# A change to a kernel

A Trainium2 kernel in raw Bass. Each change is traced through the code before it is run; then its result is given, and at the end why.

## The inputs

From the reference program:

~~~python
D_MODEL = 1024
BATCH = 1
SEQ = 512
DEPTH = 2
DEC_BATCH = 8
DEC_SEQ = 4
PAST_LEN = 256
PAGE_SIZE = 128
N_EVEN = (DEPTH + 1) // 2
N_ODD = DEPTH // 2
RET_HEADS = 4
RET_DK = 128
RET_DV = 128
RET_CHUNK = 128
RET_THETA = 10000.0
SG_GROUPS = 4
SG_CH = 128
SG_CHUNK = 128
RET_W = RET_HEADS * RET_DK
SG_W = SG_GROUPS * SG_CH
EVEN_IN = 4 * RET_W + 2 * SG_W
EVEN_OUT = RET_HEADS * RET_DV + SG_W
NSA_HEADS = 16
NSA_KV = 4
HEAD_DIM = D_MODEL // NSA_HEADS
NSA_REP = NSA_HEADS // NSA_KV
NSA_Q_W = NSA_HEADS * HEAD_DIM
NSA_KV_W = 6 * NSA_KV * HEAD_DIM
ODD_IN = NSA_Q_W + NSA_KV_W + 3 * NSA_HEADS
CMP_LEN = 32
CMP_STRIDE = 16
SEL_BLK = 64
SEL_TOPK = 16
SEL_QBLK = 64
WINDOW = 512
WIN_BLK = 128
ROPE_DIM = HEAD_DIM // 4
ROPE_THETA = 500000.0
ATTN_SCALE = HEAD_DIM ** -0.5
D_FF = ((8 * D_MODEL // 3 + 127) // 128) * 128
CONV_W = 3
EPS = 1e-6
NEG = -1e30
FORCE = 1e9
kernel_name = 'retnet_gmlp_nsa_convffn_hybrid_step'
~~~

The reference program's inputs, by name, type and shape:

~~~text
x_prompt: float32 [1, 512, 1024]
x_sample: float32 [8, 4, 1024]
state_ret: float32 [1, 8, 4, 128, 128]
cache_cmp: float32 [1, 20, 128, 2, 4, 64]
cache_sel: float32 [1, 20, 128, 2, 4, 64]
state_win: float32 [1, 8, 256, 2, 4, 64]
state_ffn: float32 [2, 8, 2, 5632]
page_table: int32 [8, 2]
norm_mix_pre: float32 [2, 1024]
norm_mix_post: float32 [2, 1024]
norm_ffn_pre: float32 [2, 1024]
norm_ffn_post: float32 [2, 1024]
e_w_in: float32 [1, 1024, 3072]
e_w_out: float32 [1, 1024, 1024]
e_sg_ln_g: float32 [1, 512]
e_sg_ln_b: float32 [1, 512]
e_sg_w: float32 [1, 4, 128, 128]
e_sg_b: float32 [1, 4, 128]
o_w_in: float32 [1, 1024, 2608]
o_w_out: float32 [1, 1024, 1024]
o_pe_k: float32 [1, 32, 64]
o_pe_v: float32 [1, 32, 64]
o_phi_k: float32 [1, 32, 64, 64]
o_phi_v: float32 [1, 32, 64, 64]
f_w_in: float32 [2, 1024, 5632]
f_conv_w: float32 [2, 3, 5632]
f_conv_b: float32 [2, 5632]
f_w_out: float32 [2, 2816, 1024]
~~~

## The kernel

This version passes the check below. Parts that the changes do not touch are left out, as marked.

~~~python
from contextlib import ExitStack
import numpy as np
import concourse.bass as bass
from concourse import mybir
F32 = mybir.dt.float32
F32R = mybir.dt.float32r
ALU = mybir.AluOpType
ACT = mybir.ActivationFunctionType
AX_X = mybir.AxisListType.X
P = 128
D = 1024
DC = D // P
SEQ, DB, DS = 512, 8, 4
NS = DB * DS
T = NS + SEQ
TH = T // 2
TQ = T // 4
NT = 1 + SEQ // P
RH, DK = 4, 128
# ... lines 20 to 22 left out
PAST, PAGE = 256, 128
NPG = PAST // PAGE
KS = PAST + DS
# ... lines 26 to 31 stand in the diff
BIG = 3e38
UNIT = 2048
THETA_E = 1.0 / (10000.0 ** np.linspace(0.0, 1.0, DK // 2))
# ... lines 35 to 38 left out
def shape_constants():
    pos = np.concatenate([np.tile(PAST + np.arange(DS), DB), np.arange(SEQ)]).astype(np.float64)
# ... lines 41 to 67 left out
    c["same_s"] = same.astype(np.float64)
    c["row_of_s"] = (np.arange(DS)[:, None] == (s % DS)[None, :]).astype(np.float64)
# ... lines 70 to 113 left out
class Order:
    def __init__(self, eng, chain):
        self.eng, self.chain, self.count, self.last = eng, chain, {}, None
    def __call__(self, ins, sem=None):
        sem = self.chain if sem is None else sem
# ... lines 119 to 121 left out
    def wait(self):
        self.eng.wait_ge(*self.last)
def build_program(nc, a, o):
    with ExitStack() as ctx:
        sems = {}
        def sem(name):
            if name not in sems:
                sems[name] = ctx.enter_context(nc.semaphore(name))
            return sems[name]
        place = {"at": 16512}
        def sb(name, shape, dt=F32, at=None):
            size = int(np.prod(shape[1:])) * 4
            size = (size + 31) // 32 * 32
            off = place["at"] if at is None else at
            assert off + size <= nc.sbuf_usable_end, (name, off, size)
            t = nc.alloc_sbuf_tensor_at(name, shape, dt, offset=off)
            if at is None:
                place["at"] = off + size
            return t
# ... lines 141 to 149 left out
        kcs = sb("kcs", [P, DB, 2, NCS])
        vcs = sb("vcs", [2 * NCS, DB, P])
        pe_bias = sb("pe_bias", [P, 2])
        rq, rr = sb("rq", [P, TQ]), sb("rr", [P, TQ])
        R0 = place["at"]
        y = sb("y", [P, DC, T])
        aH, aL = sb("aH", [P, FH, T], F32R), sb("aL", [P, FH, T], F32R)
# ... lines 157 to 160 left out
        gated = sb("gated", [P, T])
# ... lines 162 to 165 left out
        sqf = [conv[:, 0, 0:T], conv[:, 1, 0:T]]
        sqm_t = sb("sqm", [P, 2, T], at=R0 + DC * T * 4)
        sqm = [sqm_t[:, 0, :], sqm_t[:, 1, :]]
        end_ffn = place["at"]
        place["at"] = R0
        qT, kT = sb("qT", [P, RH, T]), sb("kT", [P, RH, T])
        vN, svn = sb("vN", [P, NT, 512]), sb("svn", [P, NT, 512])
        silu_g, uT = sb("silu_g", [P, RH, T]), sb("uT", [P, RH, T])
        kN, qd, st = sb("kN", [P, RH, P]), sb("qd", [P, RH, P]), sb("st", [P, RH, P])
        decay, inner = sb("decay_sb", [P, RH, P]), sb("inner", [P, RH, P])
        sgb, wmT, sgw = sb("sgb", [P, 4, P]), sb("wmT", [P, 4, P]), sb("sgw", [P, 4, P])
        wmS = sb("wmS", [NS, 4, NS])
        cosE, sinE, swp = sb("cosE", [P, T]), sb("sinE", [P, T]), sb("swp", [P, T])
        qdec, qdecs = sb("qdec", [P, RH, P]), sb("qdecs", [P, RH, NS])
        kdec, batch_of = sb("kdec", [P, 8]), sb("batch_of_sb", [NS, DB])
        decs, same_s, row_of_s = sb("decs", [NS, RH, NS]), sb("same_sb", [NS, NS]), sb("row_sb", [4, NS])
        lng, lnb, lnt = sb("lng", [P, 512]), sb("lnb", [P, 512]), sb("lnt", [P, 512])
        tril = sb("tril", [P, P])
        lns = sb("lns", [P, 4, NT * 4])
        vB = sb("vB", [NS, DB, P])
        s0 = sb("s0", [P, DB, 2, P])
        place["at"] = R0
# ... lines 188 to 197 stand in the diff
        kcP, vcP, vcPt = sb("kcP", [P, 2, NCP]), sb("vcP", [NCP, 2, P]), sb("vcPt", [P, 2, NCP])
        qS = sb("qS", [P, DB, 2, 32])
        O1 = place["at"]
        phiK2, phiV2 = sb("phiK2", [P, CL, P]), sb("phiV2", [P, CL, P])
        cPT = sb("cPT", [P, 4, SEQ])
        place["at"] = O1
# ... lines 204 to 210 left out
        place["at"] = O1
        rowsb = sb("rowsb", [P, 2, 2, NPG, 512], at=R0)
        newb = sb("newb", [DS, 2, 2, 512])
        kTs = sb("kTs", [P, 2, 2, KS])
        mask_s, pair_of = sb("mask_s_sb", [P, KS]), sb("pair_of_sb", [P, 2, NCS])
        sms, prs, pTs = sb("sms", [P, 2, KS]), sb("prs", [P, 2, KS]), sb("pTs", [P, 2, 3, P])
        css, csm, cpb = sb("css", [P, DB, NCS]), sb("csm", [P, DB]), sb("cpb", [P, DB, 2, NCS])
        cpTs = sb("cpTs", [2 * NCS, DB, P])
# ... lines 219 to 223 left out
        yout = sb("yout", [P, NT, D], at=R0 + DC * T * 4 + 64)
        gemm = [ctx.enter_context(nc.psum_tensor(f"gemm{n}", [P, 2, 512], F32)) for n in range(2)]
        misc = ctx.enter_context(nc.psum_tensor("misc", [P, 4, 512], F32))
        b4, b5, b6, b7 = (misc[:, n, :] for n in range(4))
# ... lines 228 to 230 left out
        def by4(ap):
            return ap.rearrange("p (a b) -> p a b", a=4)
# ... lines 233 to 239 left out
        root_ready, rec_ready, rstd_ready = sem("root_ready"), sem("rec_ready"), sem("rstd_ready")
        x_ready, y_scaled = sem("x_ready"), sem("y_scaled")
        pe_c, act_c, dve_c, pool_c = sem("pe_chain"), sem("act_chain"), sem("dve_chain"), sem("pool_chain")
        loads = sem("first_loads")
# ... lines 244 to 251 stand in the diff
        ln_var, ln_root, svn_ready = sem("ln_var"), sem("ln_root"), sem("svn_ready")
        swapped, roped = sem("swapped"), sem("roped")
        k_turned, k_ready, in_done, in_ready, qd_ready = sem("k_turned"), sem("k_ready"), sem("in_done"), sem("in_ready"), sem("qd_ready")
# ... lines 255 to 282 left out
        RS = misc[:, 1:3, 0:TH]
        N_BAR = 4
        block = ctx.enter_context(nc.Block())
        def meet(eng, order, n):
            order(eng.drain(), phase)
            eng.wait_ge(phase, N_BAR * (n + 1))
# ... lines 289 to 295 left out
        def unit_source(u):
# ... lines 297 to 301 left out
            elif kind == "odd_in":
# ... lines 303 to 305 left out
            elif kind == "ffn_in":
# ... lines 307 to 323 left out
        for u in range(len(UNITS)):
            total[u % 2] += 16 * (2 if UNITS[u][0] == "ffn_in" else 1)
            landed.append(total[u % 2])
# ... lines 327 to 332 stand in the diff
                    sp.dma_start(dst, src).then_inc(raw_ready[u % 2], 16)
        @block.tensor
        def _(pe):
            order = Order(pe, pe_c)
            def turn(out, in_, sem_=None, k=P, base=0):
                ins = pe.transpose(out, in_, ident[base:base + k, base:base + k])
                if sem_ is not None:
                    order(ins, sem_)
                return ins
# ... lines 342 to 344 left out
            def feature_chunk(u, j, nk, xh, xl, fill=None):
# ... lines 346 to 348 left out
                for k in range(nk):
                    if fill is not None:
                        pe.wait_ge(h_ready, DC * fill + k + 1)
                    at = k * width + (j * P if width == 256 else 0)
                    wh, wl = wH[:, u % 2, at:at + P], wL[:, u % 2, at:at + P]
                    for part, (w, x) in enumerate(((wh, xh), (wh, xl), (wl, xh))):
                        for n in range(2):
                            ins = pe.matmul(gemm[c % 2][:, n, 0:TH], w, x[:, k, n * TH:(n + 1) * TH],
                                            start=(k == 0 and part == 0), stop=(k == nk - 1 and part == 2))
                order(ins, gemm_done)
            def token_chunk(u, t, width=256, fill=None):
# ... lines 360 to 362 left out
                for k in range(DC):
# ... lines 364 to 367 left out
                    for part, (x, w) in enumerate(((xh, wh), (xh, wl), (xl, wh))):
                        ins = pe.matmul(gemm[c % 2][:, 0, 0:width], x, w,
# ... lines 370 to 373 left out
            def square_sum(n, m, sq):
                pe.wait_ge(sq_ready, DC * n + m + 1)
                if m == 0 and n:
                    pe.wait_ge(root_ready, n)
                for q in range(4):
                    ins = pe.matmul(b4[32 * q:32 * q + 32, 0:TQ], mean_d[:, :], sq[m % 2][:, q * TQ:(q + 1) * TQ],
                                    start=(m == 0), stop=(m == DC - 1))
                order(ins, sq_used)
            def spread_rstd(n):
                pe.wait_ge(rec_ready, n + 1)
                for q in range(4):
                    ins = pe.matmul(misc[:, 1 + q // 2, (q % 2) * TQ:(q % 2 + 1) * TQ], spread[:, q, :], rr[:, :],
                                    start=True, stop=True)
                order(ins, rstd_ready)
            pe.wait_ge(loads, LOADS)
            pe.wait_ge(consts, 3)
            for dc in range(DC):
                if dc >= 2:
                    pe.wait_ge(xt_ready, dc - 1)
                for t in range(4):
                    turn(misc[:, dc % 2, t * P:(t + 1) * P], xin[:, t + 1, dc * P:(dc + 1) * P])
# ... lines 395 to 437 stand in the diff
                lo, hi = chunk_cols(c)
                pe.wait_ge(roped, 8)
                if c:
                    pe.wait_ge(k_ready, c)
                for h in range(RH):
                    turn(b4[:, h * P:(h + 1) * P], kT[:, h, lo:hi], k_turned if h == RH - 1 else None)
                if c:
                    pe.wait_ge(in_ready, c)
                for h in range(RH):
                    ins = pe.matmul(b5[:, h * P:(h + 1) * P], kT[:, h, lo:hi], qT[:, h, lo:hi], start=True, stop=True)
# ... lines 448 to 460 left out
                for h in range(RH):
                    ins = pe.matmul(b7[:, h * P:(h + 1) * P], kN[:, h, :], vN[:, c + 1, h * P:(h + 1) * P], start=True, stop=True)
                order(ins, st_done)
            def retention_sample():
                pe.wait_ge(k_ready, 4)
                for h in range(RH):
                    turn(b4[0:NS, h * P:(h + 1) * P], kT[:, h, 0:NS], k_turned if h == RH - 1 else None)
                pe.wait_ge(in_ready, 4)
                for h in range(RH):
                    ins = pe.matmul(b5[0:NS, h * NS:(h + 1) * NS], kT[:, h, 0:NS], qT[:, h, 0:NS], start=True, stop=True)
# ... lines 471 to 476 left out
                for h in range(RH):
# ... lines 478 to 487 left out
                    if h:
                        pe.wait_ge(s0_ready, h)
# ... lines 490 to 505 stand in the diff
                if UNITS[u][3] == 5:
                    for t in range(NT):
                        token_chunk(u, t)
# ... lines 509 to 514 stand in the diff
                    retention(n - 8)
            retention_sample()
            pe.wait_ge(s0_ready, RH)
            pe.wait_ge(o_ev, 5)
            for h in range(RH):
                pe.wait_ge(hsq, h + 1)
                for n in range(2):
                    ins = pe.matmul(misc[32 * h:32 * h + 32, n, 0:TH], mean_k[:, :], swp[:, n * TH:(n + 1) * TH],
# ... lines 523 to 525 left out
            for h in range(RH):
                if h:
                    pe.wait_ge(ret_ready, h)
                for n in range(2):
                    ins = pe.matmul(misc[:, 2 + n, 0:TH], spread[:, h, :], kT[:, 1, n * TH:(n + 1) * TH], start=True, stop=True)
                order(ins, hspread)
            pe.wait_ge(svn_ready, 1)
            for c in range(NT):
                if c >= 2:
                    pe.wait_ge(mix_ready, c - 1)
                for g in range(4):
                    if c == 0:
                        ins = pe.matmul(misc[:, 0, g * NS:(g + 1) * NS], svn[0:NS, 0, g * P:(g + 1) * P], wmS[:, g, :], start=True, stop=True)
                    else:
                        ins = pe.matmul(misc[:, c % 2, g * P:(g + 1) * P], svn[:, c, g * P:(g + 1) * P], wmT[:, g, :], start=True, stop=True)
                order(ins, mixed)
            meet(pe, order, 1)
            def project_out(first, fill, n):
                for i in range(4):
                    unit(first + i)
                    for j in range(2):
                        feature_chunk(first + i, j, DC, hH, hL, fill if i == j == 0 else None)
                        if 2 * i + j:
                            square_sum(n, 2 * i + j - 1, sqm)
                square_sum(n, DC - 1, sqm)
                spread_rstd(n)
# ... lines 552 to 746 left out
            for m in finish_turn:
                pe.wait_ge(x_ready, DC * (FINAL_POST + 1))
                for half in range(2):
# ... lines 750 to 753 left out
                    for z, t in enumerate(tiles):
                        w = NS if t == 0 else P
                        turn(misc[0:w, n % 2, z * P:(z + 1) * P],
                             xT[:, m, tile_start(t):tile_start(t) + w], out_turned if z == len(tiles) - 1 else None)
        @block.scalar
        def _(act):
            order = Order(act, act_c)
            def activate(out, in_, func, sem_=None, **kw):
                order(act.activation(out, in_, func, **kw), sem_)
            def split_hi(u):
# ... lines 764 to 768 left out
                activate(unit_view(wH, u), unit_view(raw, u), ACT.Copy, hi_ready)
# ... lines 770 to 773 left out
            def root(n):
# ... lines 775 to 777 left out
                activate(rq[:, :], b4[:, 0:TQ], ACT.Sqrt, root_ready, bias=eps[:, 0:1])
            def fill_hi(fill, k, src):
                if k == 0 and fill:
                    act.wait_ge(gemm_done, FIRST_CHUNK[FILL_AFTER[fill]])
                activate(hH[:, k, :], src, ACT.Copy, h_hi)
            def norm_fill(pf, fill):
                for k in range(DC):
                    act.wait_ge(ht_ready, DC * pf + k + 1)
                    fill_hi(fill, k, y[:, k, :])
            def chunk_ready(c):
                act.wait_ge(gemm_done, c + 1)
                return gemm[c % 2]
            split_hi(0)
# ... lines 791 to 822 stand in the diff
                what = UNITS[u][2]
                for j in range(UNITS[u][3]):
                    c = FIRST_CHUNK[u] + j
                    if what < 4:
# ... lines 827 to 830 left out
                        activate(halves(swp[0:64, :]), ps[64:128, :, 0:TH], ACT.Copy)
                        activate(halves(swp[64:128, :]), ps[0:64, :, 0:TH], ACT.Copy, swapped)
                    elif what in (6, 7):
                        activate(halves(silu_g[:, 2 * (what - 6) + j, :]), chunk_ready(c)[:, :, 0:TH], ACT.Silu, evacuated[c % 2])
                    elif what in (8, 9):
                        activate(halves(uT[:, 2 * (what - 8) + j, :]), chunk_ready(c)[:, :, 0:TH], ACT.Copy, evacuated[c % 2])
                if n == 1:
                    act.wait_ge(ln_var, 1)
                    activate(lns[:, 2, :], lns[:, 1, :], ACT.Sqrt, ln_root, bias=eps[:, 0:1], scale=1.0 / P)
# ... lines 840 to 846 left out
            activate(halves(kT[:, 0, :]), misc[:, 0:2, 0:TH], ACT.Sqrt, hroot, bias=eps[:, 0:1])
            for k in range(DC):
                if k < 4:
                    act.wait_ge(ret_ready, k + 1)
                elif k == 4:
                    act.wait_ge(mix_ready, NT)
                fill_hi(1, k, qT[:, k, :] if k < 4 else uT[:, k - 4, :])
            meet(act, order, 1)
            def project_out(first, n):
                for i in range(4):
                    split_hi(first + i + 1)
                    for j in range(2):
                        c, m = FIRST_CHUNK[first + i] + j, 2 * i + j
                        activate(halves(y[:, m, :]), chunk_ready(c)[:, :, 0:TH], ACT.Copy, evacuated[c % 2])
# ... lines 861 to 1030 left out
            order.wait()
# ... lines 1032 to 1037 left out
            for n in range(2 * DC):
# ... lines 1039 to 1043 left out
                else:
                    activate(yout[:, 2:5, m * P:(m + 1) * P], misc[:, 1, 0:3 * P].rearrange("p (t f) -> p t f", t=3), ACT.Copy, out_ev)
        @block.vector
        def _(dve):
# ... lines 1048 to 1053 left out
            def rec(n):
                dve.wait_ge(root_ready, n + 1)
                if n:
                    dve.wait_ge(rstd_ready, n)
                order(dve.reciprocal(rr[:, :], rq[:, :]), rec_ready)
                dve.wait_ge(rstd_ready, n + 1)
# ... lines 1060 to 1062 left out
            def norm_fill(n, fill):
                rec(n)
                for k in range(DC + 1):
                    if k < DC:
                        order(dve.scalar_tensor_tensor(halves(y[:, k, :]), halves(xT[:, k, :]), gains[:, k, NORM_GAIN[n]:NORM_GAIN[n] + 1],
                                                       RS, ALU.mult, ALU.mult), ht_ready)
                    if k:
                        fill_lo(fill, k - 1, y[:, k - 1, :])
            def residual(n):
                rec(n)
                for k in range(DC + 1):
                    if k < DC:
                        order(dve.scalar_tensor_tensor(halves(y[:, k, :]), halves(y[:, k, :]), gains[:, k, NORM_GAIN[n]:NORM_GAIN[n] + 1],
                                                       RS, ALU.mult, ALU.mult), y_scaled)
# ... lines 1077 to 1079 left out
                order.wait()
            dve.wait_ge(xt_turned, DC)
            order(dve.tensor_copy(xT[:, :, 0:NS], misc[:, 2, 0:DC * NS].rearrange("p (c t) -> p c t", c=DC)), gain_ready)
# ... lines 1083 to 1097 stand in the diff
                order.wait()
                order(dve.tensor_reduce(lns[:, 3, :], allx, AX_X, ALU.add))
                order.wait()
                order(dve.tensor_scalar(lns[:, 0, :], lns[:, 3, :], -1.0 / P, None, ALU.mult))
                order.wait()
                order(dve.tensor_tensor(allx, allx, per_group(0), ALU.add))
                for t in range(NT):
                    order.wait()
                    order(dve.tensor_tensor(lnt[:, :], svn[:, t, :], svn[:, t, :], ALU.mult))
                    order.wait()
                    order(dve.tensor_reduce(lns[:, 1, 4 * t:4 * t + 4], by4(lnt[:, :]), AX_X, ALU.add),
# ... lines 1109 to 1111 left out
                order.wait()
                order(dve.tensor_tensor(allx, allx, per_group(3), ALU.mult))
                for op, vec in ((ALU.mult, lng), (ALU.add, lnb)):
                    order.wait()
                    order(dve.tensor_tensor(svn[:, :, :], svn[:, :, :], vec[:, :].unsqueeze(1).to_broadcast([P, NT, 512]), op),
                          svn_ready if vec is lnb else None)
            def rope(c, what, j):
# ... lines 1119 to 1122 left out
                order(dve.scalar_tensor_tensor(halves(dst[:, h, :]), gemm[c % 2][:, :, 0:TH], scale, halves(cosE[:, :]),
                                               ALU.mult, ALU.mult), evacuated[c % 2])
                order(dve.scalar_tensor_tensor(swp[:, :], swp[:, :], scale, sinE[:, :], ALU.mult, ALU.mult))
                order.wait()
                order(dve.tensor_tensor(dst[:, h, :], dst[:, h, :], swp[:, :], ALU.add), roped)
            def retention(c):
# ... lines 1129 to 1132 left out
                order(dve.tensor_tensor(kN[:, :, :], by4(b4), kdec[:, 0:4].unsqueeze(2).to_broadcast([P, 4, P]), ALU.mult), k_ready)
                order(dve.tensor_tensor(qd[:, :, :], qT[:, :, lo:hi], qdec[:, :, :], ALU.mult), qd_ready)
                dve.wait_ge(in_done, c + 1)
                order(dve.tensor_tensor(inner[:, :, :], by4(b5), decay[:, :, :], ALU.mult), in_ready)
                dve.wait_ge(o_done, c + 1)
                order(dve.tensor_copy(qT[:, :, lo:hi], by4(b6)), o_ev)
                dve.wait_ge(st_done, c + 1)
                if c == 0:
                    order(dve.tensor_copy(st[:, :, :], by4(b7)), st_ready)
                else:
                    for h in range(RH):
                        order(dve.scalar_tensor_tensor(st[:, h, :], st[:, h, :], float(GAMMA[h] ** P), b7[:, h * P:(h + 1) * P],
                                                       ALU.mult, ALU.add), st_ready if h == RH - 1 else None)
            def retention_sample():
                dve.wait_ge(k_turned, 5)
                order(dve.tensor_tensor(kN[0:NS, :, :], by4(b4[0:NS, :]), kdec[0:NS, 4:8].unsqueeze(2).to_broadcast([NS, 4, P]), ALU.mult), k_ready)
                order(dve.tensor_tensor(qd[:, :, 0:NS], qT[:, :, 0:NS], qdecs[:, :, :], ALU.mult), qd_ready)
                dve.wait_ge(in_done, 5)
                order(dve.tensor_tensor(inner[0:NS, :, 0:NS], b5[0:NS, 0:4 * NS].rearrange("p (h i) -> p h i", h=4), decs[:, :, :], ALU.mult), in_ready)
                for h in range(RH):
                    if h:
                        dve.wait_ge(s0_done, h)
                    order(dve.tensor_tensor(vB[:, :, :], vN[0:NS, 0, h * P:(h + 1) * P].unsqueeze(1).to_broadcast([NS, DB, P]),
                                            batch_of[:, :].unsqueeze(2).to_broadcast([NS, DB, P]), ALU.mult), vb_ready)
                    dve.wait_ge(s0_done, h + 1)
                    for bb, bank in enumerate((b7, b4)):
                        part = s0[:, 4 * bb:4 * bb + 4, h % 2, :]
                        order(dve.scalar_tensor_tensor(part, part, float(GAMMA[h] ** DS), by4(bank), ALU.mult, ALU.add),
# ... lines 1161 to 1163 left out
            for n in range(12):
# ... lines 1165 to 1167 left out
                for j in range(UNITS[u][3]):
# ... lines 1169 to 1171 left out
                    elif what in (4, 5, 10, 11):
                        dve.wait_ge(gemm_done, c + 1)
                        dst = vN if what < 6 else svn
# ... lines 1175 to 1180 stand in the diff
            dve.wait_ge(hroot, 1)
            order(dve.reciprocal(kT[:, 1, :], kT[:, 0, :]), hrec)
            for h in range(RH):
                dve.wait_ge(hspread, h + 1)
                order(dve.tensor_tensor(halves(qT[:, h, :]), halves(qT[:, h, :]), misc[:, 2:4, 0:TH], ALU.mult))
                order.wait()
                order(dve.tensor_tensor(qT[:, h, :], qT[:, h, :], silu_g[:, h, :], ALU.mult), ret_ready)
            for c in range(NT):
# ... lines 1189 to 1191 left out
                ps = misc[:, c % 2, 0:4 * w].rearrange("p (g i) -> p g i", g=4)
                if c:
                    order(dve.tensor_tensor(kT[:, :, 0:P], ps, sgb[:, :, :], ALU.add))
                else:
                    for g in range(4):
                        order(dve.tensor_tensor(kT[:, g, 0:NS].rearrange("p (b i) -> p b i", b=DB), ps[:, g, :].rearrange("p (b i) -> p b i", b=DB),
                                                sgb[:, g, 0:DS].unsqueeze(1).to_broadcast([P, DB, DS]), ALU.add))
                order.wait()
                order(dve.tensor_tensor(uT[:, :, cols], uT[:, :, cols], kT[:, :, 0:w], ALU.mult), mix_ready)
                order.wait()
            for k in range(DC):
                fill_lo(1, k, qT[:, k, :] if k < 4 else uT[:, k - 4, :])
            meet(dve, order, 1)
# ... lines 1205 to 1207 left out
            def ffn(layer):
                first = F0 if layer == 0 else F1
                for half in range(2):
                    for i in range(FH):
                        u, e = first + half * (FH + DC) + i, (2 * layer + half) * FH + i
                        U = up[e % 2]
                        for j in range(2):
                            w = rows_t[:, i, 32 * (2 * j + half):32 * (2 * j + half) + 32]
                            dve.wait_ge(tap0, 2 * e + j + 1)
                            order(dve.scalar_tensor_tensor(conv[:, j, :], U[:, j, 1:1 + CW], w[:, 17:18], conv[:, j, :], ALU.mult, ALU.add))
                            order.wait()
# ... lines 1219 to 1244 left out
            order.wait()
            meet(dve, order, 2)
            for n in range(11):
# ... lines 1248 to 1250 left out
                if what in (4, 6, 8, 0, 1, 2, 3):
# ... lines 1252 to 1264 left out
                    order.wait()
                    order(dve.tensor_tensor(x1, ta, tb, ALU.subtract))
                    order(dve.tensor_tensor(x2, tc, td, ALU.add), o_ropes)
                    order.wait()
            order(dve.memset(qS[:, :, :, :], 0.0))
            dve.wait_ge(qs_turned, 1)
            order.wait()
# ... lines 1272 to 1275 left out
            def mask(n):
# ... lines 1277 to 1283 left out
                if n % 8 == 0:
# ... lines 1285 to 1290 left out
                    order.wait()
                    order(dve.tensor_reduce(cmx[:, :], cs[:, :, :], AX_X, ALU.max))
                    order.wait()
                    order(dve.tensor_tensor(cs[:, :, :], cs[:, :, :], cmx[:, :].unsqueeze(2).to_broadcast([P, R, NCP]), ALU.subtract), c_sub)
            def scale(n):
# ... lines 1296 to 1300 left out
                order.wait()
                gate = gN[:, qt + 1, (br + 1) * 16 + g * R + r:(br + 1) * 16 + g * R + r + 1]
                order(dve.tensor_scalar(pr[:, n % 2, 0:keys], pr[:, n % 2, 0:keys], rscale[:, n % 2:n % 2 + 1], gate, ALU.mult, ALU.mult), scaled)
                if n % 8 == 0:
                    dve.wait_ge(c_exped, n // 8 + 1)
                    order(dve.tensor_reduce(crs[:, 0, :], cs[:, :, :], AX_X, ALU.add))
                    order.wait()
                    order(dve.tensor_tensor(cs[:, :, :], cs[:, :, :], cvalid[:, qt, :].unsqueeze(1).to_broadcast([P, R, NCP]), ALU.mult))
                    order(dve.reciprocal(crs[:, 1, :], crs[:, 0, :]))
                    order.wait()
                    order(dve.tensor_tensor(crs[:, 0, :], crs[:, 1, :], gN[:, qt + 1, g * R:(g + 1) * R], ALU.mult))
                    order.wait()
# ... lines 1313 to 1345 left out
            order.wait()
# ... lines 1347 to 1349 left out
            order.wait()
            order(dve.reciprocal(rsc[:, :, 2], rss[:, :, 2]))
            order.wait()
            dve.wait_ge(gs_in, GS_LOADS)
            order(dve.tensor_tensor(rsc[:, :, 2], rsc[:, :, 2], gS[:, :, 0], ALU.mult))
            order.wait()
            order(dve.tensor_tensor(css[:, :, :], css[:, :, :], rsc[:, :, 2].unsqueeze(2).to_broadcast([P, DB, NCS]), ALU.mult))
            order.wait()
            for j in range(2):
                order(dve.tensor_tensor(cpb[:, :, j, :], css[:, :, :], pair_of[:, j, :].unsqueeze(1).to_broadcast([P, DB, NCS]), ALU.mult),
                      z_ready if j else None)
            for b in range(DB):
                for br in range(2):
# ... lines 1363 to 1366 left out
                    order(dve.tensor_tensor_reduce(sms[:, br, :], gemm[0][:, br, 0:KS], mask_s[:, :], -SCALE, BIG, ALU.add, ALU.min,
                                                   nms[:, b, br:br + 1]), s_masked)
                for br in range(2):
# ... lines 1370 to 1372 left out
                    order.wait()
                    order(dve.tensor_scalar(prs[:, br, :], prs[:, br, :], rsc[:, b, br:br + 1], gS[:, b, br + 1:br + 2], ALU.mult, ALU.mult), s_scaled)
            dve.wait_ge(o_hi, 17)
            order(dve.tensor_tensor(hL[:, :, 0:NS], oSt[:, :, :], hH[:, :, 0:NS].bitcast(F32), ALU.subtract), o_lo)
            meet(dve, order, 5)
            project_out(O_OUT)
            residual(5)
            norm_fill(6, 4)
# ... lines 1381 to 1383 left out
        def _(pool):
# ... lines 1385 to 1389 left out
                             (gin[4:6, :], a["norm_ffn_pre"]), (gin[6:8, :], a["norm_ffn_post"])):
                pool.dma_start(dst, src).then_inc(loads, 16)
# ... lines 1392 to 1414 stand in the diff
                             (kdec[:, :], a["kdecay"]), (batch_of[:, :], a["batch_of"]), (same_s[:, :], a["same_s"]), (row_of_s[:, :], a["row_of_s"]),
                             (tril[:, :], a["tril_t"]), (cosE[:, :], a["cos_even"]), (sinE[:, :], a["sin_even"]),
                             (sgw[:, :, :], a["e_sg_w"][0].rearrange("g i j -> i g j")),
                             (sgb[:, :, :], by4(a["e_sg_b"].rearrange("n g i -> n (g i)").to_broadcast([P, 4 * P]))),
                             (lng[:, :], a["e_sg_ln_g"].to_broadcast([P, 512])), (lnb[:, :], a["e_sg_ln_b"].to_broadcast([P, 512]))):
                pool.dma_start(dst, src).then_inc(e_in, 16)
# ... lines 1421 to 1436 left out
            meet(pool, order, 1)
            def ffn(layer):
# ... lines 1439 to 1443 left out
                order.wait()
# ... lines 1445 to 1482 left out
            order.wait()
            for phi, name in ((phiK2, "o_phi_k"), (phiV2, "o_phi_v")):
                for g in range(2):
                    pool.dma_start(phi[64 * g:64 * g + 64, :, 64 * g:64 * g + 64], a[name][0].rearrange("l d e -> d l e")).then_inc(o_in, 16)
            win_out = o["win_sample"][0].rearrange("b s z g d -> b s (z g d)")
            pool.dma_start(win_out[:, 0:PAST, :], a["state_win"][0].rearrange("b s z g d -> b s (z g d)")).then_inc(rows_out_done, 16)
            pool.wait_ge(o_ropes, 7)
            for br, name in enumerate(("cmp_rows", "sel_rows", "win")):
# ... lines 1491 to 1495 left out
                else:
                    for b in range(DB):
                        pool.dma_start(win_out[b, PAST:KS, :], kvN[DS * b:DS * (b + 1), 0, 512 * br:512 * br + 512]).then_inc(rows_out_done, 16)
# ... lines 1499 to 1504 left out
            meet(pool, order, 3)
            for dst, src in ((causal[:, :], a["causal"]), (cmask[:, :, :], by4(a["cmp_mask"])), (cvalid[:, :, :], by4(a["cmp_valid"]))):
# ... lines 1507 to 1510 left out
            meet(pool, order, 4)
            order(pool.memset(gS[:, :, :], 0.0))
            order.wait()
            for g in range(G):
                for r in range(R):
                    at = 32 * g + DS * r
                    pool.dma_start(gS[at:at + DS, :, :], scratch.rearrange("(b n) h e -> n h b e", b=DB)[:, g * R + r, :, :]).then_inc(gs_in, 16)
            for dst, src in ((mask_s[:, :], a["mask_s"]), (pair_of[:, :, :], a["pair_of"].rearrange("p (j m) -> p j m", j=2))):
                pool.dma_start(dst, src).then_inc(gs_in, 16)
            for b in range(DB):
                if b >= 2:
                    pool.wait_ge(os_done, b - 1)
                for pg in range(NPG):
                    page = pool.value_load(a["page_table"][b:b + 1, pg:pg + 1], min_val=0, max_val=N_POOL - 1)
                    pool.dma_start(rowsb[:, b % 2, 0, pg, :], a["cache_sel"][0, page].rearrange("t z g d -> t (z g d)")).then_inc(row_in[b % 2], 16)
                pool.dma_start(rowsb[:, b % 2, 1, :, :], a["state_win"][0, b].rearrange("(q t) z g d -> t q (z g d)", q=NPG)).then_inc(row_in[b % 2], 16)
                pool.dma_start(newb[:, b % 2, :, :], kvN[DS * b:DS * (b + 1), 0, 512:1536].rearrange("s (e w) -> s e w", e=2)).then_inc(row_in[b % 2], 16)
            meet(pool, order, 5)
            ffn(1)
            pool.wait_ge(out_ev, 2 * DC)
            pool.dma_start(o["y_sample"].rearrange("b s d -> (b s) d"), yout[0:NS, 0, :]).then_inc(out_stored, 16)
            pool.dma_start(o["y_prompt"][0].rearrange("(t p) d -> p t d", p=P), yout[:, 1:NT, :]).then_inc(out_stored, 16)
# ... lines 1533 to 1539 stand in the diff
ODD_LOADS = 16 * 6
BIN_LOADS = 16 * 3
ROWS_OUT = 16 * (1 + 3 + 2 + DB)
# ... lines 1543 to 1569 left out
~~~

## The check

Each version is built for the chip and then run in the instruction-level simulator with its race detector on. The run must end, and the outputs must be finite and agree with the reference within bounds. A version can fail by a data race, a semaphore race, a deadlock, NaN or inf, wrong values, a read of memory that it has not written, or a refusal by the build. The simulator fills memory that was never written with NaN and refuses most reads of bytes that still belong to an earlier tile. The race detector takes semaphore waits and drains, with what follows from them, as order. Queue order serves between TensorE's matmuls and transposes, except in the row-tile case below; on another engine it does not order a compute instruction's write after an earlier compute instruction's read, whatever the distance. It also counts as data races, when nothing orders them, two engines on one PSUM bank and 32-partition quadrant, reads included; two matmuls from different row tiles of one tiling mode into one bank and quadrant; and two Pool instructions in which different Q7 cores both read or both write the same 16 partitions, the cores being counted from each operand's start partition. A wait on an engine's compute instruction covers its earlier compute instructions. Most reads of SBUF or PSUM bytes last written under another tensor's name are refused, padding included.

## Change 1, to the kernel above

~~~diff
--- before.py
+++ after.py
@@ -26,6 +26,7 @@
 NCP = (SEQ - 32) // 16 + 1
 NCS = (PAST + DS - 32) // 16 + 1
 CL = 32
+NBLK = (2 * DB + 1) * NCS
 EPS = 1e-6
 SCALE = HD ** -0.5
 NEG = -1e30
@@ -188,10 +189,10 @@
         xin = sb("xin", [P, NT, D])
         gin = sb("gin", [8, D])
         phiK, phiV = sb("phiK", [P, CL, P]), sb("phiV", [P, CL, P])
-        cT = sb("cT", [P, 2, DB, PAST])
-        pages = sb("pages", [P, 4, 256])
-        peT, pe_in = sb("peT", [P, 2, CL]), sb("pe_in", [CL, 2, P])
-        vct = sb("vct", [P, DB, 2, NCS])
+        cT = sb("cT", [P, 2, 2 * DB + 1, PAST])
+        pages = sb("pages", [P, 4, 512])
+        pe_in = sb("pe_in", [CL, 2, P])
+        vct = sb("vct", [P, DB, 2, NCS], at=R0 + (DC + 2) * T * 4)
         place["at"] = R0
         qN, kvN, gN = sb("qN", [P, NT, D]), sb("kvN", [P, NT, 3 * 512]), sb("gN", [P, NT, 48])
         cosO, sinO, rt = sb("cosO", [P, NT, 8]), sb("sinO", [P, NT, 8]), sb("rt", [P, 4, NT * 32])
@@ -244,8 +245,8 @@
         consts = sem("consts_set")
         xt_turned, xt_ready, gain_turned, gain_ready = sem("xt_turned"), sem("xt_ready"), sem("gain_turned"), sem("gain_ready")
         phi_in, page_in = sem("phi_in"), [sem(f"page_in{n}") for n in range(4)]
-        page_turned, page_ev = sem("page_turned"), sem("page_ev")
-        pe_turned, pe_ev, bias_done, bias_ev = sem("pe_turned"), sem("pe_ev"), sem("bias_done"), sem("bias_ev")
+        page_turned, page_ev, pe_in_land = sem("page_turned"), sem("page_ev"), sem("pe_in_land")
+        pe_clear, phi_clear, pe_turned, pe_ev, bias_ev = sem("pe_clear"), sem("phi_clear"), sem("pe_turned"), sem("pe_ev"), sem("bias_ev")
         cmp_done, cmp_ev, vct_turned, vct_ev = sem("cmp_done"), sem("cmp_ev"), sem("vct_turned"), sem("vct_ev")
         e_in = sem("e_in")
         gate_turned, gate_ready, gates_s, gates_sev = sem("gate_turned"), sem("gate_ready"), sem("gates_s"), sem("gates_sev")
@@ -327,6 +328,12 @@
         @block.sync
         def _(sp):
             for u in range(LAST_UNIT):
+                if u == 2:
+                    sp.wait_ge(phi_clear, 2)
+                    for z, phi in enumerate((phiK, phiV)):
+                        name = ("o_phi_k", "o_phi_v")[z]
+                        for g in range(2):
+                            sp.dma_start(phi[64 * g:64 * g + 64, :, 64 * g:64 * g + 64], a[name][0].rearrange("l d e -> d l e")).then_inc(phi_in, 16)
                 if u >= 2:
                     sp.wait_ge(lo_ready, u - 1)
                 for dst, src in unit_source(u):
@@ -395,43 +402,40 @@
                 turn(misc[:, 2, dc * NS:(dc + 1) * NS], xin[0:NS, 0, dc * P:(dc + 1) * P], xt_turned, k=NS)
             for dc in range(DC):
                 turn(misc[:, 3, dc * 8:(dc + 1) * 8], gin[:, dc * P:(dc + 1) * P], gain_turned if dc == DC - 1 else None, k=8)
+            pe.wait_ge(gain_ready, 2)
+            pe.wait_ge(pe_in_land, 64)
+            for z in range(2):
+                turn(misc[:, 0, 32 * z:32 * z + CL], pe_in[:, z, :], pe_turned, k=CL)
+            for n in range(DB * NPG):
+                bank = (n + 1) % 4
+                pe.wait_ge(page_in[n % 4], 16 * (n // 4 + 1))
+                if n >= 4:
+                    pe.wait_ge(page_ev, n - 3)
+                elif n == 3:
+                    pe.wait_ge(pe_ev, 1)
+                for zj in range(4):
+                    turn(misc[:, bank, zj * P:(zj + 1) * P], pages[:, n % 4, zj * P:(zj + 1) * P], page_turned if zj == 3 else None)
+            pe.wait_ge(page_ev, DB * NPG)
+            pe.wait_ge(pe_clear, 1)
             pe.wait_ge(phi_in, PHI_LOADS)
-            pe.wait_ge(gain_ready, 2)
             for z in range(2):
-                turn(b7[:, 32 * z:32 * z + CL], pe_in[:, z, :], pe_turned, k=CL)
-            pe.wait_ge(pe_ev, 1)
-            for z in range(2):
-                for l in range(CL):
-                    ins = pe.matmul(b7[:, 128 + z:129 + z], (phiK, phiV)[z][:, l, :], peT[:, z, l:l + 1],
-                                    start=(l == 0), stop=(l == CL - 1))
-                order(ins, bias_done)
-            pe.wait_ge(bias_ev, 1)
-            for z in range(2):
-                for b in range(DB):
-                    for pg in range(NPG):
-                        n = (z * DB + b) * NPG + pg
-                        pe.wait_ge(page_in[n % 4], 16 * (n // 4 + 1))
-                        if n >= 2:
-                            pe.wait_ge(page_ev, n - 1)
-                        for j in range(2):
-                            turn(misc[:, n % 2, j * P:(j + 1) * P], pages[:, n % 4, j * P:(j + 1) * P],
-                                 page_turned if j else None)
-                pe.wait_ge(page_ev, (z + 1) * DB * NPG)
                 if z:
                     pe.wait_ge(cmp_ev, 1)
                 for l in range(CL):
-                    ins = pe.matmul(b7[:, 0:2 * DB * NCS], (phiK, phiV)[z][:, l, :],
-                                    cT[:, :, :, :].rearrange("p j b t -> p (j b) t")[:, :, l:l + 16 * (NCS - 1) + 1:16],
-                                    start=(l == 0), stop=(l == CL - 1))
-                order(ins, cmp_done)
+                    ins = pe.matmul(b7[:, 0:NBLK], (phiK, phiV)[z][:, l, :],
+                                    cT[:, z, :, l:l + 16 * (NCS - 1) + 1:16], start=(l == 0), stop=(l == CL - 1))
+                    if l == CL - 1:
+                        order(ins, cmp_done)
+                    elif z == 0 and l % 3 == 2 and l // 3 < DC:
+                        square_sum(0, l // 3, sqm)
+                    elif z == 1 and l == 2:
+                        spread_rstd(0)
             pe.wait_ge(cmp_ev, 2)
             for b in range(DB):
-                turn(misc[0:2 * NCS, b // 4, (b % 4) * P:(b % 4 + 1) * P], vct[:, b, :, :].rearrange("p j m -> p (j m)"),
+                turn(gemm[1][0:2 * NCS, b // 4, (b % 4) * P:(b % 4 + 1) * P], vct[:, b, :, :].rearrange("p j m -> p (j m)"),
                      vct_turned if b == DB - 1 else None)
+            pe.wait_ge(vct_ev, 1)
             meet(pe, order, 0)
-            for m in range(DC):
-                square_sum(0, m, sqm)
-            spread_rstd(0)
             def chunk_cols(c):
                 return (NS + P * c, NS + P * (c + 1))
             def retention(c):
@@ -490,16 +494,16 @@
                     for bb, bank in enumerate((b7, b4)):
                         ins = pe.matmul(bank, kN[0:NS, h, :], vB[:, 4 * bb:4 * bb + 4, :], start=True, stop=True)
                     order(ins, s0_done)
-            pe.wait_ge(e_in, E_LOADS)
-            for g in range(4):
-                turn(b7[:, g * P:(g + 1) * P], sgw[:, g, :], gate_turned if g == 3 else None)
-            pe.wait_ge(gate_ready, 1)
-            pe.wait_ge(rstd_ready, 1)
+            def gate_weights():
+                pe.wait_ge(e_in, E_LOADS)
+                for g in range(4):
+                    turn(b7[:, g * P:(g + 1) * P], sgw[:, g, :], gate_turned if g == 3 else None)
+                pe.wait_ge(gate_ready, 1)
+                for g in range(4):
+                    ins = pe.matmul(b5[0:NS, g * NS:(g + 1) * NS], row_of_s[:, :],
+                                    wmT[0:4, g, 0:4].unsqueeze(1).to_broadcast([4, DB, 4]), start=True, stop=True)
+                order(ins, gates_s)
             pe.wait_ge(h_ready, DC)
-            for g in range(4):
-                ins = pe.matmul(b5[0:NS, g * NS:(g + 1) * NS], row_of_s[:, :],
-                                wmT[0:4, g, 0:4].unsqueeze(1).to_broadcast([4, DB, 4]), start=True, stop=True)
-            order(ins, gates_s)
             for n in range(12):
                 u = E_IN + n
                 unit(u)
@@ -509,6 +513,8 @@
                 else:
                     for j in range(2):
                         feature_chunk(u, j, DC, hH, hL)
+                if n == 2:
+                    gate_weights()
                 if n == 7:
                     pe.wait_ge(gates_sev, 1)
                 if n >= 8:
@@ -791,32 +797,31 @@
             for dc in range(DC):
                 act.wait_ge(xt_turned, dc + 1)
                 activate(xT[:, dc, NS:T], misc[:, dc % 2, :], ACT.Copy, xt_ready)
+            act.wait_ge(pe_clear, 1)
             act.wait_ge(pe_turned, 2)
-            activate(peT[:, :, :], b7[:, 0:64].rearrange("p (z l) -> p z l", z=2), ACT.Copy, pe_ev)
-            act.wait_ge(bias_done, 2)
-            activate(pe_bias[:, :], b7[:, 128:130], ACT.Copy, bias_ev)
-            for z in range(2):
-                if z:
-                    act.wait_ge(cmp_done, 1)
-                for b in range(DB):
-                    for pg in range(NPG):
-                        n = (z * DB + b) * NPG + pg
-                        act.wait_ge(page_turned, n + 1)
-                        activate(cT[:, :, b, pg * PAGE:(pg + 1) * PAGE], misc[:, n % 2, 0:2 * P].rearrange("p (j t) -> p j t", j=2),
-                                 ACT.Copy, page_ev)
-                act.wait_ge(cmp_done, z + 1)
-                act.wait_ge(bias_ev, 1)
-                activate((kcs, vct)[z][:, :, :, :].rearrange("p b j m -> p j b m"),
-                         b7[:, 0:2 * DB * NCS].rearrange("p (j b m) -> p j b m", j=2, b=DB), ACT.Identity, cmp_ev,
-                         bias=pe_bias[:, z:z + 1])
-            act.wait_ge(vct_turned, 1)
-            activate(vcs[:, :, :], misc[0:2 * NCS, 0:2, :].rearrange("p a (b e) -> p (a b) e", b=4), ACT.Copy, vct_ev)
-            meet(act, order, 0)
+            activate(cT[:, :, 2 * DB, 0:CL], misc[:, 0, 0:64].rearrange("p (z l) -> p z l", z=2), ACT.Copy, pe_ev)
+            for n in range(DB * NPG):
+                b, pg = n // NPG, n % NPG
+                act.wait_ge(page_turned, n + 1)
+                activate(cT[:, :, 0:2 * DB, :].rearrange("p z (j b) t -> p z j b t", j=2)[:, :, :, b, pg * PAGE:(pg + 1) * PAGE],
+                         misc[:, (n + 1) % 4, :].rearrange("p (z j t) -> p z j t", z=2, j=2), ACT.Copy, page_ev)
             act.wait_ge(gain_ready, 2)
             for m in range(DC):
                 square(0, m, xT[:, m, :], sqm)
             root(0)
+            def take_blocks(z):
+                act.wait_ge(cmp_done, z + 1)
+                activate(pe_bias[:, z:z + 1], b7[:, 2 * DB * NCS:2 * DB * NCS + 1], ACT.Copy, bias_ev)
+                act.wait_ge(bias_ev, z + 1)
+                activate((kcs, vct)[z][:, :, :, :].rearrange("p b j m -> p j b m"),
+                         b7[:, 0:2 * DB * NCS].rearrange("p (j b m) -> p j b m", j=2, b=DB), ACT.Identity, cmp_ev,
+                         bias=pe_bias[:, z:z + 1])
+            take_blocks(0)
             norm_fill(0, 0)
+            take_blocks(1)
+            act.wait_ge(vct_turned, 1)
+            activate(vcs[:, :, :], gemm[1][0:2 * NCS, 0:2, :].rearrange("p a (b e) -> p (a b) e", b=4), ACT.Copy, vct_ev)
+            meet(act, order, 0)
             for n in range(12):
                 u = E_IN + n
                 split_hi(u + 1)
@@ -1083,15 +1088,16 @@
             dve.wait_ge(gain_turned, 1)
             order(dve.tensor_copy(gains[:, :, :], misc[:, 3, 0:DC * 8].rearrange("p (c t) -> p c t", c=DC)), gain_ready)
             split_lo(0)
+            norm_fill(0, 0)
             meet(dve, order, 0)
-            norm_fill(0, 0)
-            dve.wait_ge(e_in, E_LOADS)
-            dve.wait_ge(gate_turned, 1)
-            order(dve.tensor_tensor(wmT[:, :, :], by4(b7), tril[:, :].unsqueeze(1).to_broadcast([P, 4, P]), ALU.mult), gate_ready)
-            dve.wait_ge(gates_s, 1)
-            order(dve.tensor_tensor(wmS[:, :, :], b5[0:NS, 0:4 * NS].rearrange("p (g i) -> p g i", g=4),
-                                    same_s[:, :].unsqueeze(1).to_broadcast([NS, 4, NS]), ALU.mult), gates_sev)
+            def gate_weights():
+                dve.wait_ge(gate_turned, 1)
+                order(dve.tensor_tensor(wmT[:, :, :], by4(b7), tril[:, :].unsqueeze(1).to_broadcast([P, 4, P]), ALU.mult), gate_ready)
+                dve.wait_ge(gates_s, 1)
+                order(dve.tensor_tensor(wmS[:, :, :], b5[0:NS, 0:4 * NS].rearrange("p (g i) -> p g i", g=4),
+                                        same_s[:, :].unsqueeze(1).to_broadcast([NS, 4, NS]), ALU.mult), gates_sev)
             def layer_norm():
+                dve.wait_ge(e_in, E_LOADS)
                 allx = svn[:, :, :].rearrange("p t (g c) -> p (t g) c", g=4)
                 def per_group(row):
                     return lns[:, row, :].unsqueeze(2).to_broadcast([P, 4 * NT, P])
@@ -1175,6 +1181,8 @@
                         order(dve.tensor_copy(dst[:, j, 256 * (what % 2):256 * (what % 2) + 256], gemm[c % 2][:, 0, 0:256]), evacuated[c % 2])
                 if n == 1:
                     layer_norm()
+                elif n == 2:
+                    gate_weights()
                 if n >= 8:
                     retention(n - 8)
             retention_sample()
@@ -1392,23 +1400,21 @@
             order(pool.memset(mean_d[:, :], 1.0 / D), consts)
             order(pool.memset(mean_k[:, :], 1.0 / DK), consts)
             order(pool.memset(eps[:, :], EPS), consts)
-            def load_phi(phiK, phiV, pe_in, sem_):
-                for phi, name in ((phiK, "o_phi_k"), (phiV, "o_phi_v")):
-                    order(pool.memset(phi[:, :, :], 0.0))
-                order.wait()
-                for z, (phi, name) in enumerate(((phiK, "o_phi_k"), (phiV, "o_phi_v"))):
-                    for g in range(2):
-                        pool.dma_start(phi[64 * g:64 * g + 64, :, 64 * g:64 * g + 64], a[name][0].rearrange("l d e -> d l e")).then_inc(sem_, 16)
-                        pool.dma_start(pe_in[:, z, 64 * g:64 * g + 64], a[("o_pe_k", "o_pe_v")[z]][0]).then_inc(sem_, 16)
-            load_phi(phiK, phiV, pe_in, phi_in)
             for z in range(2):
-                for b in range(DB):
-                    for pg in range(NPG):
-                        n = (z * DB + b) * NPG + pg
-                        if n >= 4:
-                            pool.wait_ge(page_turned, n - 3)
-                        page = pool.value_load(a["page_table"][b:b + 1, pg:pg + 1], min_val=0, max_val=N_POOL - 1)
-                        pool.dma_start(pages[:, n % 4, :], a["cache_cmp"][0, page, :, z].rearrange("t g d -> t (g d)")).then_inc(page_in[n % 4], 16)
+                for g in range(2):
+                    pool.dma_start(pe_in[:, z, 64 * g:64 * g + 64], a[("o_pe_k", "o_pe_v")[z]][0]).then_inc(pe_in_land, 16)
+            order(pool.memset(cT[:, :, 2 * DB, :], 0.0), pe_clear)
+            def load_page(n):
+                if n >= 4:
+                    pool.wait_ge(page_turned, n - 3)
+                page = pool.value_load(a["page_table"][n // NPG:n // NPG + 1, n % NPG:n % NPG + 1], min_val=0, max_val=N_POOL - 1)
+                pool.dma_start(pages[:, n % 4, :], a["cache_cmp"][0, page].rearrange("t z g d -> t (z g d)")).then_inc(page_in[n % 4], 16)
+            for n in range(4):
+                load_page(n)
+            for phi in (phiK, phiV):
+                order(pool.memset(phi[:, :, :], 0.0), phi_clear)
+            for n in range(4, DB * NPG):
+                load_page(n)
             meet(pool, order, 0)
             for dst, src in ((decay[:, :, :], by4(a["decay"])), (decs[:, :, :], by4(a["decay_s"])),
                              (qdec[:, :, :], by4(a["qdecay"].to_broadcast([P, 4 * P]))), (qdecs[:, :, :], by4(a["qdecay_s"].to_broadcast([P, 4 * NS]))),
@@ -1533,7 +1539,7 @@
             pool.wait_ge(out_stored, 32)
             pool.wait_ge(rows_stored, 64 * N_FFN_HALVES)
 LOADS = 16 * 8
-PHI_LOADS = 16 * 8
+PHI_LOADS = 16 * 4
 E_LOADS = 16 * 15
 ROWS_LAND = 16 * 12
 N_POOL = (DB * NPG * 5 + 3) // 4
~~~

### Trace

1. Hunks in order.
- Constants: adds `NBLK = (2*8+1)*15 = 255`.
- SBUF: `cT` grows to [P,2,17,256] and `pages` to [P,4,512]; `peT` goes; `vct` moves to `R0+(DC+2)*T*4`.
- Semaphores: adds `pe_in_land`, `pe_clear`, `phi_clear`; drops `bias_done`.
- Sync: phi DMAs are issued at `u == 2`.
- PE: `pe_in` is turned into misc bank 0, pages into banks `(n+1)%4`; pe column 240 rides in the phi matmuls; square_sum and spread_rstd run inside them; the vct turn goes to `gemm[1]`.
- PE: `gate_weights` moves to after unit n == 2.
- ACT: new evacuation order, `take_blocks`, `norm_fill` before the barrier.
- DVE: `norm_fill(0,0)` before the barrier; gate weights at n == 2; `e_in` wait moves into `layer_norm`.
- Pool: single page pass of 16 loads, memsets of the cT pad block and of phi.
- `PHI_LOADS` becomes 64.

2. SBUF layout from R0, with T = 544. xin is 0..20480, gin 20480..24576, phiK to 40960, phiV to 57344, cT 2*17*256*4 = 34816 to 92160, pages 8192 to 100352, pe_in 1024 to 101376. y is 0..17408, sqm 17408..21760, vct 21760..22720. Do y, sqm and vct destroy live xin or gin? ACT's first write of sqm follows `act.wait_ge(gain_ready, 2)` and the page_turned waits, all behind PE's last xin and gin transposes. y follows root_ready, vct follows cmp_done. All are later than those reads. vct is 960 bytes, a multiple of 32, and is written whole. This closes.

3. Phi loads. Pool issues four pages with no page_turned wait, then memsets phiK and phiV, so phi_clear reaches 2. SP waits `phi_clear, 2`, then issues 4 DMAs = 64 = `PHI_LOADS`. PE waits for that before the first phi matmul. pe_in: 4 DMAs of 16 = 64, matching `pe_wait 64`. Units 0 and 1 need no phi, so no cycle forms.

4. Block shapes. The rhs `cT[:, z, :, l:l+225:16]` has 17*15 = 255 columns, within one bank; the last index is 31+224 = 255, inside 256. Block 16 is zeroed by Pool over 0..255 and overwritten at 0..31 by ACT after `pe_clear`. Column 240 takes m = 0 of that block, that is positions l = 0..31, which hold pe: its sum is the bias. The others of that block are unused. `NBLK` and `2*DB*NCS` agree.

5. PSUM at the start of the new PE sequence. Who last used each bank? The xT loop writes `misc[:, dc % 2, ...]` and waits `pe.wait_ge(xt_ready, dc - 1)` for dc >= 2. At dc = 6 the wait is 5, at dc = 7 it is 6. So PE knows that ACT's copies dc = 0..5 are done. Copy dc = 6 reads bank 0, and copy dc = 7 reads bank 1; neither is waited on.
Next come transposes into banks 2 and 3, then `pe.wait_ge(gain_ready, 2)` and `pe.wait_ge(pe_in_land, 64)`. After them `turn(misc[:, 0, 32*z:...], pe_in...)` writes bank 0.

6. Does either wait bring in ACT's copies 7 and 8? gain_ready is raised by two DVE copies: the first after `dve.wait_ge(xt_turned, DC)`, the second after `dve.wait_ge(gain_turned, 1)`. Both semaphores come from PE, and DVE does not wait on xt_ready between them. pe_in_land is raised by Pool DMAs issued without any wait on ACT. So nothing orders ACT's `activate(xT[:, 6, NS:T], misc[:, 0, :], ACT.Copy, xt_ready)` before the pe_in transpose into bank 0: a write after an unfinished read, on the same bank and same quadrants, over columns 0..63.

7. Page n = 0 uses bank (0+1)%4 = 1, all 512 columns. Its waits are `page_in[0]` at 16 and nothing else, since `pe_ev` is waited only at n == 3. page_in comes from a Pool DMA without waits. ACT's copy of dc = 7 from bank 1 is therefore also unordered. Banks 2 and 3 (n = 1, 2) were read by DVE and are covered by gain_ready 2. For comparison, the old code turned pe_in into b7 and waited `pe_ev`, which ACT raises after all eight copies, before it touched banks 0 and 1; that cover is gone. The Trainium skill's PSUM page says hardware does not arbitrate two engines on a bank and quadrant, reads included, and asks for a semaphore guard by bank.

8. Remaining page trips. n = 3 writes bank 0 after `pe_ev, 1`; n = 4 writes bank 1 after `page_ev, 1`; n = 15 waits 12, its bank's previous user n = 11. Page slot n%4 is reloaded after `page_turned, n-3`, right. `page_ev, 16` precedes the phi matmuls in b7 and square_sum in b4.

9. Interleaving. square_sum runs at l = 2, 5, ..., 23 for m = 0..7 in b4, while the phi group is in b7: separate banks, so no first-matmul clear crosses. spread_rstd in banks 1 and 2 waits for rec_ready. ACT does root(0) and `take_blocks(0)` before `norm_fill(0, 0)`, so `cmp_ev, 1` arrives and PE reaches z = 1, l = 2, then DVE's y and ACT's `norm_fill` can proceed. No cycle. z = 1 overwrites b7 after ACT's cmp_ev, which also covers its pe_bias read.

10. Tail. vct transposes after `cmp_ev, 2` into gemm[1], ACT reads after vct_turned, PE waits `vct_ev`, then the barrier. gate_weights at n == 2 uses b7 and b5 before retention; DVE runs its part at the same n, with the `e_in` wait already passed in layer_norm at n == 1. Both close.

11. Weighing. Steps 5 to 7 leave two unordered PSUM pairs between PE and ACT, on banks 0 and 1, present in the wait graph whatever the timing. They are met before anything else in the changed stretch; no other fault was found. The forecast is a data race, on the pe_in transpose or the first page transpose against the last xT copies.

Verdict before the run: it fails with a data race (chance of passing: 5 in 100).

### Result

The version failed with a data race.

~~~text
PsumBankConflict: PSUM bank conflict (core 0): PE WRITE(misc) and the earlier Activation READ(misc) both use PSUM bank 4, partitions 0-31, and nothing orders them: the earlier instruction is Activation instruction #8 and engine PE is only synchronized with Activation instructions through #7.
Prior Instruction I-13884 : ACT Activation wait:S[xt_turned]>=7 out=[dt.float32@xT_49_set+3296:[[4352, 128], [1, 512]]] in=[dt.float32@misc_set:[[2048, 128], [1, 512]], 0, 1, 0] func=ActivationFunctionType.Copy  update:S[xt_ready]++1
Current Instruction I-491 :  PE Matmult wait:S[pe_in_land]>=64 out=[dt.float32@misc_set:[[2048, 128], [1, 32]]] in=[dt.float32@ident_sb_55_set:[[128, 32], [1, 32]], dt.float32@pe_in_116_set:[[256, 32], [1, 128]]] start_tensor_calc=True stop_tensor_calc=True is_transpose=True tile_size=(32, 128) tile_position=(0, 0)  update:S[pe_turned]++1
~~~

## Trying a fix

Steps 5 to 7 found this fault. The message's PE I-491 is the first pe_in transpose into misc bank 0 (PSUM bank 4); Activation #8, I-13884, is the copy at dc = 6, offset 6*544+32 = 3296. PE must wait for all eight copies, which also covers page 0 in bank 1.

~~~diff
--- before.py
+++ after.py
@@ -404,4 +404,5 @@
                 turn(misc[:, 3, dc * 8:(dc + 1) * 8], gin[:, dc * P:(dc + 1) * P], gain_turned if dc == DC - 1 else None, k=8)
             pe.wait_ge(gain_ready, 2)
+            pe.wait_ge(xt_ready, DC)
             pe.wait_ge(pe_in_land, 64)
             for z in range(2):
~~~

xt_ready rises once per xT copy and reaches 8, so the new wait orders both last reads before banks 0 and 1 are written. Those copies need only xt_turned, which PE has raised by then, so no cycle forms. Page banks, b4, b7 and gemm[1] were retraced and close. What remains is a second fault hidden behind this first stop, perhaps in left-out helpers that formerly ran after the barrier; a pass is likelier. Chance of passing: 85 in 100.

The patched version passed the check.

The run confirms that the added wait leaves no reported conflict; the patched version was not run on a chip. It cures the fault and keeps the whole change. It gives up the overlap of the `pe_in` transposes with the copy of dc = 7: bank 0 alone needs a count of 7, and the eighth copy matters only to page 0 in bank 1. That second pair was never reported by itself.

## Why change 1 failed

The rule that decides the case is in the check's text and on the Trainium skill's PSUM page: two engines on one bank and quadrant need an order, reads included. Before the change, ACT's own `pe_ev` carried it. On a chip the collision raises `PSUM_COLLISION`, and colliding reads mostly get wrong data; the transpose could also overwrite columns 0..63 before they are copied, when the timing overlaps (not run).

The trace in hindsight. The forecast was right, and steps 5 to 7 decided it. Two details of the trace are loosely worded. Step 5 says "Next come transposes into banks 2 and 3", but those into bank 2 stand inside the xT loop and raise `xt_turned`; only those into bank 3 follow it. Step 4's "`NBLK` and `2*DB*NCS` agree" is wrong if read as equality: they are 255 and 240, and 240 is the index of the bias column. The failing run stopped at bank 0, so it says nothing of step 7's bank 1 pair. The pass of the patched version leaves the layout, shape and interleaving checks of steps 2 to 4 and 8 to 10 without an objection from the simulator.

To carry over. When a PE write is moved into a PSUM bank that an earlier ping-pong loop used, count how many of the reader's evacuations the loop's last wait covers, and check that each bank's last read is ordered before that bank is rewritten.
